# A change to a kernel

A Trainium2 kernel in raw Bass. Each change is traced through the code before it is run; then its result is given, and at the end why.

## The inputs

From the reference program:

~~~python
D_MODEL = 1024
BATCH = 1
SEQ = 512
DEPTH = 1
DEC_BATCH = 8
DEC_SEQ = 1
PAST_LEN = 4096
PAGE_SIZE = 128
HG_HEADS = 8
HG_FDIM = 64
HG_IDIM = 64
HG_W = HG_HEADS * HG_FDIM
HG_IW = HG_HEADS * HG_IDIM
RET_HEADS = 4
RET_DK = 128
RET_DV = 128
RET_QW = RET_HEADS * RET_DK
RET_VW = RET_HEADS * RET_DV
D_FF = 2816
CONV_W = 3
PLE_DIM = 256
CHUNK = 64
ROPE_BASE = 10000.0
EPS = 1e-6
IN_SPLITS = (HG_W, HG_W, HG_IW, HG_IW, RET_QW, RET_QW, RET_VW, RET_VW, D_MODEL, D_MODEL)
IN_COLS = 2 * HG_W + 2 * HG_IW + 2 * RET_QW + 2 * RET_VW + 2 * D_MODEL
kernel_name = 'hybrid_hgrn2_retention_convffn_step'
_drawn_inputs = setup_inputs
def setup_inputs(seed: int = 0) -> dict:
    key = jax.random.key(seed)
    ks = jax.random.split(key, 24)
    def nrm(k, shape, scale):
        return jax.random.normal(k, shape, jnp.float32) * scale
    def gain(k, shape):
        return 1.0 + 0.05 * jax.random.normal(k, shape, jnp.float32)
    return {
        'x_prompt': nrm(ks[0], (BATCH, SEQ, D_MODEL), 1.0),
        'x_sample': nrm(ks[1], (DEC_BATCH, DEC_SEQ, D_MODEL), 1.0),
        'state_hgrn': nrm(ks[2], (DEPTH, DEC_BATCH, HG_HEADS, HG_FDIM, HG_IDIM), 0.5),
        'state_ret': nrm(ks[3], (DEPTH, DEC_BATCH, RET_HEADS, RET_DK, RET_DV), 1.0),
        'state_conv': nrm(ks[4], (DEPTH, DEC_BATCH, CONV_W - 1, D_FF), 1.0),
        'p_prompt': nrm(ks[5], (DEPTH, BATCH, SEQ, PLE_DIM), 1.0),
        'p_sample': nrm(ks[6], (DEPTH, DEC_BATCH, DEC_SEQ, PLE_DIM), 1.0),
        'lb_logits': nrm(ks[7], (DEPTH + 1, HG_W), 0.5),
        'w_in': nrm(ks[8], (DEPTH, D_MODEL, IN_COLS), D_MODEL ** -0.5),
        'g_mix': gain(ks[9], (DEPTH, D_MODEL)),
        'g_hg_out': gain(ks[10], (DEPTH, HG_IW)),
        'g_ret_out': gain(ks[11], (DEPTH, RET_VW)),
        'w_br_hg': nrm(ks[12], (DEPTH, HG_IW, D_MODEL), HG_IW ** -0.5),
        'w_br_ret': nrm(ks[13], (DEPTH, RET_VW, D_MODEL), RET_VW ** -0.5),
        'w_out': nrm(ks[14], (DEPTH, D_MODEL, D_MODEL), D_MODEL ** -0.5),
        'g_ffn': gain(ks[15], (DEPTH, D_MODEL)),
        'w_up': nrm(ks[16], (DEPTH, D_MODEL, 2 * D_FF), D_MODEL ** -0.5),
        'conv_w': nrm(ks[17], (DEPTH, CONV_W, D_FF), CONV_W ** -0.5),
        'conv_b': nrm(ks[18], (DEPTH, D_FF), 0.01),
        'w_down': nrm(ks[19], (DEPTH, D_FF, D_MODEL), D_FF ** -0.5),
        'g_ple': gain(ks[20], (DEPTH, D_MODEL)),
        'w_ple': nrm(ks[21], (DEPTH, PLE_DIM, D_MODEL), PLE_DIM ** -0.5),
        'w_ple_gate': nrm(ks[22], (DEPTH, D_MODEL, D_MODEL), D_MODEL ** -0.5),
        'g_final': gain(ks[23], (D_MODEL,)),
    }
def setup_inputs(seed=0):
    import zlib
    import numpy as np
    out = dict(_drawn_inputs(seed))
    spreads = {}
    factors = {'g_hg_out': 3.11, 'g_ret_out': 3.579, 'conv_b': 8.0, 'g_ple': 26.488}
    for name, (base, spread) in spreads.items():
        noise = np.random.default_rng([zlib.crc32(name.encode()), seed]).standard_normal(out[name].shape)
        drawn = base * np.exp(spread * noise) if base else spread * noise
        out[name] = __import__('jax').numpy.asarray(drawn.astype(out[name].dtype))
    for name, factor in factors.items():
        out[name] = (out[name] * factor).astype(out[name].dtype)
    return out
~~~

## The kernel

This version passes the check below. Parts that the changes do not touch are left out, as marked.

~~~python
import concourse.bass as bass
from concourse import mybir
from contextlib import ExitStack
NT = 512
NS = 8
TT = NT + NS
HT = TT // 2
DM = 1024
DC = DM // 128
CH = 128
NCH = NT // CH
LV = 7
FF = 2816
FC = FF // 128
# ... lines 15 to 21 stand in the diff
M_B, M_C, M_F, M_G = 3, 19, 35, 36
L_C, L_F, L_S, L_H, L_Y = 8, 16, 18, 24, 26
MERGES = LV + 1
class Steps:
    def __init__(self, eng, sem, after=None):
        self.eng, self.sem, self.base, self.k, self.it, self.per = eng, sem, 0, 0, 0, 0
        self.after = after
    def loop(self, it, per):
        self.base, self.k, self.it, self.per = self.base + self.k, 0, it, per
    def end(self, rounds):
        assert self.k == self.per, (self.k, self.per)
        self.base, self.k, self.it, self.per = self.base + rounds * self.per, 0, 0, 0
# ... lines 34 to 39 left out
def hybrid_layer(nc, x_prompt, x_sample, state_hgrn, state_ret, state_conv, p_prompt, p_sample,
# ... lines 41 to 44 left out
    fp, fr, u32 = mybir.dt.float32, mybir.dt.float32r, mybir.dt.uint32
    ALU, ACT = mybir.AluOpType, mybir.ActivationFunctionType
    MUL, ADD, SUB = ALU.mult, ALU.add, ALU.subtract
# ... lines 48 to 51 left out
    wup_v, wdn_v, wpl_v, wpg_v = tiles(w_up), tiles(w_down), tiles(w_ple), tiles(w_ple_gate)
# ... lines 53 to 75 left out
    raw = [r(f"raw{i}", [128, WMAX]) for i in range(2)]
    whi = [r(f"whi{i}", [128, WMAX], fr) for i in range(2)]
    wlo = [r(f"wlo{i}", [128, WMAX], fr) for i in range(2)]
# ... lines 79 to 86 left out
    ones1024 = r("ones1024", [128, 128])
    vc = r("vc", [128, 136])
    lbt = r("lbt", [128, 6, 4])
    eps = r("eps", [128, 1])
    ssx = r("ssx", [128, 8])
    ot = r("ot", [128, 512])
    ident = cst[:, offs["ident"]:offs["ident"] + 128]
# ... lines 94 to 177 left out
    xbh = r("xbh", [128, DC, TT], fr)
    xbl = r("xbl", [128, DC, TT], fr)
    r = Region(H0, 212832)
    hT = r("hT", [128, DC, TT])
    m1 = r("m1", [128, TT])
    m2 = r("m2", [128, TT])
    sqt = r("sqt", [128, TT])
    ssq = r("ssq", [128, TT])
    rstd = r("rstd", [128, TT])
# ... lines 187 to 192 left out
    stT = at("stT", [128, FC, 16], A0 + 40000)
    strow = at("strow", [16, FF], A0 + 48000)
    csr = at("csr", [10, FF], F0)
    r = Region((CST0 + 4 * offs["cos"] + 31) // 32 * 32, CST0 + 4 * NCST + 4 * LV * 64)
    pxh = r("pxh", [128, 2, TT], fr)
# ... lines 198 to 206 stand in the diff
    ctx = ExitStack()
    with ctx:
        def sem(name):
            return ctx.enter_context(nc.semaphore(name))
        acc = [ctx.enter_context(nc.psum_tensor(f"acc{i}", [128, 2, 512], fp)) for i in range(2)]
        lvb = ctx.enter_context(nc.psum_tensor("lvb", [128, 2, 512], fp))
        ob = ctx.enter_context(nc.psum_tensor("ob", [128, 512], fp))
        mb = ctx.enter_context(nc.psum_tensor("mb", [128, 512], fp))
        raw_loaded = [sem(f"raw_loaded{i}") for i in range(2)]
        hi_ready = sem("hi_ready")
        lo_ready = sem("lo_ready")
        lo_half = sem("lo_half")
        part_done = sem("part_done")
        acc_free = [sem(f"acc_free{i}") for i in range(2)]
        lv_full = sem("lv_full")
# ... lines 222 to 224 left out
        lv_free = [sem(f"lv_free{i}") for i in range(2)]
        misc_full = sem("misc_full")
        misc_free = sem("misc_free")
# ... lines 228 to 244 left out
        sig_ready = sem("sig_ready")
# ... lines 246 to 280 left out
        h_new = sem("h_new")
        xb_hi = sem("xb_hi")
        xb_lo = sem("xb_lo")
        ssq_ready = sem("ssq_ready")
# ... lines 285 to 291 left out
        ac_lo = sem("ac_lo")
        cs_ready = sem("cs_ready")
        p_loaded = sem("p_loaded")
        p_full = sem("p_full")
        p_hi = sem("p_hi")
# ... lines 297 to 302 stand in the diff
        stored = sem("stored")
        act_s, dve_s, pool_s = (sem(n) for n in ("act_step", "dve_step", "pool_step"))
        pe_passed, act_passed, dve_passed, pool_passed = (
            sem(n) for n in ("pe_passed", "act_passed", "dve_passed", "pool_passed"))
        def unit(sec, k, it):
            return it * 4 + (SEC[sec][0] + k)
        def parts(sec, k, it, per=4):
            return it * per + (SEC[sec][1] + k)
        def tidx(sec, k, it, per=4):
            return it * (per // 2) + (SEC[sec][2] + k) // 2
        def two(ap):
            return ap.rearrange("p (a b) -> p a b", a=2)
        def ps2(t, lo=0, hi=128):
# ... lines 316 to 321 stand in the diff
            return (ob[:], acc[1][:, 0, :], acc[1][:, 1, :], lvb[:, 0, :], lvb[:, 1, :], mb[:])[j % 6]
        block = ctx.enter_context(nc.Block())
        @block.sync
        def _(sp):
            xp = x_prompt[0].rearrange("(i p) n -> p i n", p=128)
            sp.dma_start(xtok[0:NS, 4, :], x_sample[:, 0, :]).then_inc(x_loaded[4], 16)
            for i in range(NCH):
                sp.dma_start(xtok[:, i, :], xp[:, i, :]).then_inc(x_loaded[i], 16)
            for src, b, row in ((g_mix[0], 0, 8), (lb_logits, 0, 0), (g_ffn[0], 0, 16), (g_ple[0], 0, 24),
                                (g_final, 0, 32), (g_hg_out[0], 0, 40), (g_ret_out[0], 0, 44),
                                (conv_w[0], 1, 0), (conv_b[0], 1, 66)):
# ... lines 333 to 341 stand in the diff
                at0 = 0
                for src in srcs:
                    n = src.shape[1]
                    dst = raw[k % 2][:, at0 * 128:(at0 + n) * 128].rearrange("p (c n) -> p c n", n=128)
                    sp.dma_start(dst, src).then_inc(raw_loaded[k % 2], 16)
                    at0 += n
            for sec, names in (("A", ("hq", "hf")), ("V", ("hi", "hg"))):
                with sp.Fori(0, 2) as it:
                    for k in range(4):
                        load(sec, k, it, [win_v[:, :, it * 2 + (COL[names[k % 2]] + k // 2), :]])
            for b in range(2):
                sp.wait_ge(lv_free[b], 4)
            sp.wait_ge(misc_free, 1)
            sp.dma_start(xt_dram, xstg[:]).then_inc(xt_stored, 16)
            with sp.Fori(0, 4) as it:
                for k, n in enumerate(("rq", "rk", "rv", "rg")):
                    load("B", k, it, [win_v[:, :, it + COL[n], :]])
            with sp.Fori(0, 4) as it:
                for k in range(4):
                    load("C", k, it, [win_v[:, :, it * 2 + (COL["ga" if k % 2 == 0 else "gb"] + k // 2), :]])
            with sp.Fori(0, 2) as it:
                for k in range(4):
                    load("D", k, it, [wbh_v[:, :, it * 4 + k, :], wbr_v[:, :, it * 4 + k, :]])
            sp.wait_ge(h_loaded, 16)
            sp.dma_start(ptok[:, 0:NCH, :], p_prompt[0, 0].rearrange("(i p) n -> p i n", p=128)).then_inc(p_loaded, 16)
            sp.dma_start(ptok[0:NS, 4, :], p_sample[0, :, 0, :]).then_inc(p_loaded, 16)
            sp.dma_start(conv_sample[0, :, 0, :], state_conv[0, :, 1, :]).then_inc(stored, 16)
            with sp.Fori(0, 2) as it:
                for k in range(4):
                    load("E", k, it, [wout_v[:, :, it * 4 + k, :]])
            with sp.Fori(0, 11) as it:
                for k in range(4):
                    load("F", k, it, [wup_v[:, :, it * 2 + (k // 2 + (0 if k % 2 == 0 else FC)), :]])
# ... lines 375 to 392 stand in the diff
                    sp.dma_start(y_sample[:, 0, :], ytok[0:NS, 4, :]).then_inc(stored, 16)
            sp.wait_ge(xt_stored, 16)
            sp.wait_ge(ss_stored, 80)
            sp.wait_ge(rsm_stored, 80)
            sp.wait_ge(stored, 16 * 11)
        @block.tensor
        def _(pe):
            def taken():
                pe.sem_inc(pe_passed, 1)
            def level(n):
                return lvb[:, n % 2, :]
            def wait_level(base, k, it, per):
                pe.wait_ge(lv_free[k % 2], it * (per // 2) + (base + k) // 2)
            def wait_misc(base, k, it, per):
                pe.wait_ge(misc_free, it * per + (base + k))
            def product(sec, k, it, slot, tile, chunks, w0, xh, xl, first=True, last=True, tper=4,
                        wait_unit=True, chunk_wait=None, into=None):
                if wait_unit:
                    pe.wait_ge(hi_ready, unit(sec, k, it) + 1)
                    pe.wait_ge(lo_ready, unit(sec, k, it) + 3)
                if first and into is None:
                    pe.wait_ge(acc_free[tile % 2], tidx(sec, tile, it, tper))
                sums = acc[tile % 2] if into is None else into
                n = len(chunks)
                for i, c in enumerate(chunks):
                    if chunk_wait:
                        chunk_wait(c)
                    w = slice((w0 + i) * 128, (w0 + i + 1) * 128)
                    for q, (wt, xx) in enumerate(((whi, xh), (whi, xl), (wlo, xh))):
                        for b in range(2):
                            mm = pe.matmul(sums[:, b, 0:HT], wt[slot][:, w],
                                           xx[:, c, b * HT:(b + 1) * HT],
                                           start=first and i == 0 and q == 0,
                                           stop=last and i == n - 1 and q == 2)
                if last or len(chunks) == FC // 2:
                    mm.then_inc(part_done, 1)
            C8 = range(DC)
# ... lines 430 to 494 left out
            for it in range(2):
                for k in range(4):
                    if it == 0 and k == 0:
# ... lines 498 to 503 left out
                        product("A", 0, 0, 0, 0, range(2), 0, xah, xal, last=False, wait_unit=False,
                                chunk_wait=columns_split)
                        late_columns()
                        product("A", 0, 0, 0, 0, range(2, DC), 2, xah, xal, first=False, wait_unit=False,
                                chunk_wait=columns_split)
# ... lines 509 to 653 left out
            with pe.Fori(0, 2) as it:
                for k in range(4):
                    product("E", k, it, k % 2, k, C8, 0, xah, xal,
                            chunk_wait=(lambda c: pe.wait_ge(mix_lo, c + 2)) if k == 0 else None)
            def mean_square(n):
                pe.wait_ge(p_lo, 3)
                pe.wait_ge(ssq_ready, 8 * (n + 1) + 1)
                for b in range(2):
                    pe.wait_ge(lv_free[b], (L_F, L_H)[n] // 2)
                    pe.matmul(lvb[:, b, 0:HT], ones1024[:], ssq[:, b * HT:(b + 1) * HT],
                              start=True, stop=True).then_inc(lv_full, 1)
# ... lines 665 to 669 left out
            mm.then_inc(misc_full, 1)
            product("F", 0, 0, 0, 0, C8, 0, xbh, xbl, chunk_wait=lambda c: pe.wait_ge(xb_lo, c + 1))
            mean_square(0)
            for k in range(1, 4):
                product("F", k, 0, k % 2, k, C8, 0, xbh, xbl)
            with pe.Fori(1, 11) as it:
                for k in range(4):
                    product("F", k, it, k % 2, k, C8, 0, xbh, xbl)
            def half_sum(k, it):
                if k < 2:
                    pe.wait_ge(ac_lo, FC // (2 - k) + 1)
                product("G", k, it, k % 2, k // 2, range(11 * (k % 2), 11 * (k % 2) + 11), 0, ach, acl,
                        first=k % 2 == 0, last=k % 2 == 1, tper=2)
            def conv_rows(n):
                pe.wait_ge(lv_free[n % 2], L_S // 2 + n // 2)
                for j in range(4 * n, min(4 * n + 4, FC)):
                    mm = pe.transpose(lvb[0:10, n % 2, (j % 4) * 128:(j % 4 + 1) * 128], cs[:, j, :], ident)
                mm.then_inc(lv_full, 1)
            with pe.Fori(0, 3) as it:
                for k in range(4):
                    half_sum(k, it)
            pe.wait_ge(cs_ready, FC)
            for k in range(4):
                half_sum(k, 3)
# ... lines 694 to 741 stand in the diff
            act.sem_inc(ss_stored, 16)
            act.sem_inc(rsm_stored, 16)
            def taken():
                act.sem_inc(act_passed, 1)
            def hi(sec, k, it, size=None):
                act.wait_ge(raw_loaded[k % 2], it * 64 + 32 * ((SEC[sec][0] + k) // 2 + 1))
                n = size or SIZE[sec]
                act.activation(whi[k % 2][:, 0:n], raw[k % 2][:, 0:n], ACT.Copy).then_inc(hi_ready, 1)
            def done(sec, k, it, per=4):
                act.wait_ge(part_done, parts(sec, k, it, per) + 1)
            def ahead(sec, k, it, nxt=None):
                if k < 2:
                    hi(sec, k + 2, it)
                elif nxt is None:
                    hi(sec, k - 2, it + 1)
                else:
                    hi(nxt, k - 2, 0)
# ... lines 759 to 761 left out
            for q, i in enumerate((4, 0, 1, 2, 3)):
# ... lines 763 to 767 left out
                act.activation(ssx[0:n, i:i + 1], ssx[0:n, i:i + 1], ACT.Sqrt, bias=eps[0:n],
                               scale=1.0 / DM).then_inc(x_root, 1)
# ... lines 770 to 773 left out
            act.activation(xah[:, :, NT:TT], xsm[:], ACT.Copy).then_inc(xa_hi, 1)
            for j in range(DC):
                act.wait_ge(x_tile, j + 1)
                act.activation(xah[:, j, 0:NT], x_bank(j), ACT.Copy,
                               scale=vc[:, 8 + j:9 + j]).then_inc(xa_hi, 1)
# ... lines 779 to 809 left out
            for it in range(2):
                for k in range(4):
# ... lines 812 to 816 left out
                    else:
# ... lines 818 to 820 left out
                        cols = slice(it * 256 + 128 * (k // 2), it * 256 + 128 * (k // 2) + 128)
# ... lines 822 to 833 left out
            def hgrn_chunk(it, last=False):
# ... lines 835 to 843 left out
                for k, scale in ((0, 1.0), (1, KSCALE)):
# ... lines 845 to 847 left out
                    for a, b in ((0, 64), (64, 0)):
                        act.activation(two(xs[k][a:a + 64, :]), ps2(k, b, b + 64), ACT.Copy,
                                       scale=scale).then_inc(swapped, 1)
# ... lines 851 to 956 left out
            def residual(sec, tile, it, per, gain):
# ... lines 958 to 960 left out
                act.activation(xbh[:, j, :], hT[:, j, :], ACT.Copy,
                               scale=vc[:, bass.ds(j + gain, 1)]).then_inc(xb_hi, 1)
            def inverse_rms(n):
                act.wait_ge(lv_full, (L_F, L_H)[n] + 2)
                for b in range(2):
                    act.activation(rstd[:, b * HT:(b + 1) * HT], lvb[:, b, 0:HT], ACT.Sqrt,
                                   bias=eps[:]).then_inc(lv_free[b], 1)
# ... lines 968 to 975 left out
            def ffn(it, nxt=None, first=False):
                for k in range(4):
# ... lines 978 to 980 left out
                    if first and k == 0:
                        act.activation(two(ab[0][:, 2:TT + 2]), ps2(0), ACT.Copy).then_inc(acc_free[0], 1)
                        act.wait_ge(f_first, 1)
                    if k % 2 == 0:
                        act.wait_ge(acc_free[0], tidx("F", k, it) + 1)
                        act.wait_ge(act_ready, it * 2 + (k // 2 + 1))
                        taken()
                        act.activation(cv[:, 0:NT], ab[k // 2][:, 0:NT], ACT.Identity,
                                       scale=vc[:, bass.ds(it * 2 + (48 + k // 2), 1)],
                                       bias=vc[:, bass.ds(it * 2 + (48 + 3 * FC + k // 2), 1)]).then_inc(c_first, 1)
# ... lines 991 to 995 left out
                    else:
                        act.wait_ge(act_ready, it * 2 + (k // 2 + 2))
                        taken()
                        act.activation(ach[:, it * 2 + k // 2, :], gg[:], ACT.Copy).then_inc(ac_hi, 1)
            ffn(0, first=True)
            with act.Fori(1, 10) as it:
                ffn(it)
            ffn(10, "G")
            def down(it, nxt=None):
                for k in range(4):
                    done("G", k, it)
                    ahead("G", k, it, nxt)
                    if k % 2:
                        residual("G", k // 2, it, 2, 24)
                    if nxt and k < 3:
                        w = min(512, FF - 2 * k * 512)
                        act.wait_ge(lv_full, L_S + 2 * k + 1)
                        act.activation(csr[:, 2 * k * 512:2 * k * 512 + w], lvb[0:10, 0, 0:w],
                                       ACT.Copy).then_inc(lv_free[0], 1)
            with act.Fori(0, 3) as it:
                down(it)
# ... lines 1017 to 1052 stand in the diff
        @block.vector
        def _(dve):
            def taken():
                dve.sem_inc(dve_passed, 1)
            step = Steps(dve, dve_s)
            dve.sem_inc(lo_ready, 2)
            for first in (*acc_free, rot_done, f_done, merged, o_free, ah_lo, mix_lo, ac_lo, h_new):
                dve.sem_inc(first, 1)
            def lo(sec, k, it):
                dve.wait_ge(hi_ready, unit(sec, k, it) + 1)
                n = SIZE[sec]
                dve.tensor_tensor(wlo[k % 2][:, 0:n], raw[k % 2][:, 0:n], whi[k % 2][:, 0:n].bitcast(fp),
                                  SUB).then_inc(lo_ready, 1)
            def done(sec, k, it, per=4):
                dve.wait_ge(part_done, parts(sec, k, it, per) + 1)
            def ahead(sec, k, it, nxt=None):
                if k < 2:
                    lo(sec, k + 2, it)
                elif nxt is None:
                    lo(sec, k - 2, it + 1)
                else:
                    lo(nxt, k - 2, 0)
            dve.wait_ge(misc_full, 1)
            dve.tensor_copy(xstg[:, :, NT:TT], mb[:, 0:64].rearrange("p (a b) -> p a b", b=NS)).then_inc(misc_free, 1)
            def x_copy(n):
                dve.wait_ge(lv_full, n + 1)
                h, i = n % 2, n // 2
                dve.tensor_copy(xstg[:, 4 * h:4 * h + 4, i * 128:(i + 1) * 128], m4(lvb[:, h, :])).then_inc(lv_free[h], 1)
            def token_scale(i, q):
                n = 128 if i < 4 else NS
                dve.wait_ge(x_root, q + 1)
                dve.reciprocal(ssx[0:n, i:i + 1], ssx[0:n, i:i + 1]).then_inc(x_scale, 1)
# ... lines 1085 to 1088 left out
            dve.tensor_scalar(dg[0:NS, 0:NS], ident[0:NS, 0:NS], ssx[0:NS, 4:5], float(DM), MUL, MUL).then_inc(x_diag, 1)
# ... lines 1090 to 1105 left out
            def first_lo(h):
                cols = slice(h * 512, h * 512 + 512)
# ... lines 1108 to 1248 left out
            with dve.Fori(0, 4) as it:
# ... lines 1250 to 1277 left out
                cols = qT[:, it, NT:TT], qr[:, it, NT:TT]
# ... lines 1279 to 1313 left out
            def residual(sec, tile, it, per, gain, n):
                j = it * per + tile
                dve.tensor_tensor(two(hT[:, j, :]), ps2(tile), two(hT[:, j, :]), ADD).then_inc(acc_free[tile % 2], 1)
                def low():
                    dve.wait_ge(xb_hi, it * per + (n + tile + 1))
                    dve.scalar_tensor_tensor(xbl[:, j, :], hT[:, j, :], vc[:, bass.ds(j + gain, 1)],
                                             xbh[:, j, :].bitcast(fp), MUL, SUB).then_inc(xb_lo, 1)
# ... lines 1321 to 1328 left out
            with dve.Fori(0, 2) as it:
                for k in range(4):
                    done("E", k, it)
                    low = residual("E", k, it, 4, 16, 0)
                    ahead("E", k, it)
                    low()
            def inverse_rms(n):
                for b in range(2):
                    dve.wait_ge(lv_free[b], (L_F, L_H)[n] // 2 + 1)
                step(dve.reciprocal(rstd[:], rstd[:]))
# ... lines 1339 to 1351 left out
            def ffn(it, nxt=None, first=False):
                for k in range(4):
                    done("F", k, it)
                    j = it * 2 + k // 2
                    if k % 2 == 0:
                        a = ab[k // 2]
                        if first and k == 0:
# ... lines 1359 to 1362 left out
                            dve.tensor_tensor(a[:, 2:TT + 2], a[:, 2:TT + 2], rstd[:], MUL).then_inc(f_first, 1)
                            dve.wait_ge(f_first, 1)
                        else:
                            dve.tensor_tensor(two(a[:, 2:TT + 2]), ps2(k), two(rstd[:]), MUL).then_inc(acc_free[0], 1)
# ... lines 1367 to 1372 left out
                        dve.scalar_tensor_tensor(cv[:, 0:NT], a[:, 2:NT + 2], w2, cv[:, 0:NT], MUL,
                                                 ADD).then_inc(c_ready, 1)
                    else:
                        dve.wait_ge(ac_lo, it * 2 + (k // 2 + 1))
                        dve.tensor_tensor(two(gg[:]), ps2(k), two(rstd[:]), MUL).then_inc(acc_free[1], 1)
                        ahead("F", k, it, nxt)
                        dve.wait_ge(ac_hi, it * 2 + (k // 2 + 1))
                        dve.tensor_tensor(acl[:, j, :], gg[:], ach[:, j, :].bitcast(fp), SUB).then_inc(ac_lo, 1)
            ffn(0, first=True)
            with dve.Fori(1, 10) as it:
                step.loop(it - 1, 4)
                ffn(it)
            step.end(9)
            ffn(10, "G")
            def down(it, nxt=None):
                for k in range(4):
                    done("G", k, it)
                    if k % 2:
                        low = residual("G", k // 2, it, 2, 24, 8)
                    ahead("G", k, it, nxt)
                    if k % 2:
                        low()
                    if nxt and k < 3:
                        n = 2 * k + 1
                        w = min(512, FF - n * 512)
                        dve.wait_ge(lv_full, L_S + n + 1)
                        dve.tensor_copy(csr[:, n * 512:n * 512 + w], lvb[0:10, 1, 0:w]).then_inc(lv_free[1], 1)
# ... lines 1400 to 1440 stand in the diff
                                  None, MUL)
                dve.tensor_scalar(ytok[0:n, i, from_sbuf:], last, rt[0:n, i:i + 1], None, MUL).then_inc(y_scaled[1], 1)
        @block.gpsimd
        def _(pool):
            def taken():
                pool.sem_inc(pool_passed, 1)
            step = Steps(pool, pool_s, taken)
            for first in (act_ready, ssq_ready):
                pool.sem_inc(first, 1)
            for t, v in ((ones128, 1.0 / 128), (ones1024, 1.0 / DM), (eps, EPS), (ssx, 1.0), (sbd, 0.0), (one, 1.0)):
# ... lines 1451 to 1454 left out
            def first_level(c):
                step(pool.tensor_tensor(lk[0][:], one[:].unsqueeze(2).broadcast_to([128, 4, CH]), chunk(fT, c), SUB))
# ... lines 1457 to 1522 left out
            with pool.Fori(0, 4) as it:
# ... lines 1524 to 1528 left out
                pool.tensor_tensor(qd[:], qst[:], m4(qdec), MUL).then_inc(staged, 1)
                pool.tensor_copy(qs8[:], qr[:, it, NT:TT]).then_inc(smp_staged, 1)
                outer(kr[:, it, NT:TT], 128, it * 32 + (4 * 32 + 32))
            def squares(j, n):
                pool.wait_ge(ssq_ready, j + (n + 1))
                taken()
                step(pool.tensor_tensor(sqt[:], hT[:, j, :], hT[:, j, :], MUL))
                pool.tensor_tensor(ssq[:], ssq[:], sqt[:], ADD).then_inc(ssq_ready, 1)
            pool.wait_ge(acc_free[0], tidx("E", 0, 0) + 1)
            step(pool.memset(ssq[:], 0.0))
            with pool.Fori(0, 2) as it:
                step.loop(it, 4)
                for k in range(4):
                    pool.wait_ge(acc_free[k % 2], tidx("E", k, it) + 1)
                    taken()
                    squares(it * 4 + k, 0)
            step.end(2)
            pool.wait_ge(f_first, 1)
            with pool.Fori(0, 11) as it:
                for k in range(2):
                    pool.wait_ge(acc_free[0], tidx("F", 2 * k, it) + 1)
                    taken()
                    pool.tensor_copy(cs[:, it * 2 + k, :], ab[k][:, NT:TT + 2]).then_inc(cs_ready, 1)
                    pool.wait_ge(acc_free[1], tidx("F", 2 * k + 1, it) + 1)
                    pool.wait_ge(gelu_ready, it * 2 + (k + 1))
                    pool.tensor_tensor(gg[:], gg[:], cv[:], MUL).then_inc(act_ready, 1)
            pool.wait_ge(acc_free[0], tidx("G", 0, 0, 2) + 1)
            step(pool.memset(ssq[:], 0.0))
            with pool.Fori(0, 4) as it:
                step.loop(it, 2)
                for k in range(2):
                    pool.wait_ge(acc_free[k], tidx("G", k, it, 2) + 1)
# ... lines 1561 to 1574 stand in the diff
    gamma = 1.0 - 2.0 ** (-5.0 - np.arange(4))
    inv = (f32(10000.0) ** (-np.arange(0, 128, 2, dtype=f32) / f32(128))).astype(f32)
    pos = np.concatenate([np.arange(512, dtype=f32), np.full(8, 4096.0, f32)])
    ang = (pos[None, :] * inv[:, None]).astype(f32).astype(np.float64)
    t = np.arange(128)
    s_, t_ = t[:, None], t[None, :]
    tables = {
        "ident": np.eye(128),
# ... lines 1583 to 1626 left out
~~~

## The check

Each version is built for the chip and then run in the instruction-level simulator with its race detector on. The run must end, and the outputs must be finite and agree with the reference within bounds. A version can fail by a data race, a semaphore race, a deadlock, NaN or inf, wrong values, a read of memory that it has not written, or a refusal by the build. The simulator fills memory that was never written with NaN and refuses most reads of bytes that still belong to an earlier tile.

## Change 1, to the kernel above

~~~diff
--- before.py
+++ after.py
@@ -15,7 +15,8 @@
 PD = 256
 EPS = 1e-6
 WMAX = FC // 2 * 128
-YSPLIT = 384
+YSPLIT = 448
+HSPLIT = (256, TT - 256)
 SEC = dict(A=(0, 0, 2), V=(8, 8, 10), B=(16, 16, 18), C=(32, 32, 34), D=(48, 48, 50), E=(56, 64, 66),
            F=(64, 72, 74), G=(108, 116, 118), H=(124, 132, 126))
 SIZE = dict(A=1024, V=1024, B=1024, C=1024, D=1024, E=1024, F=1024, G=WMAX, H=1280)
@@ -198,9 +199,10 @@
     pxl = r("pxl", [128, 2, TT], fr)
     r = Region(A0, B0)
     ptok = at("ptok", [128, 5, PD], F0)
-    tg = r("tg", [128, TT])
-    sgg = r("sgg", [128, TT])
-    tp = r("tp", [128, TT])
+    tg = [r(f"tg{i}", [128, HSPLIT[1]]) for i in range(2)]
+    sgg = [r(f"sgg{i}", [128, HSPLIT[1]]) for i in range(2)]
+    tp = [r(f"tp{i}", [128, HSPLIT[1]]) for i in range(2)]
+    wlh = [r(f"wlh{i}", [128, 1280], fr) for i in range(DC - 2)]
     yT = r("yT", [128, DC, TT])
     ytok = r("ytok", [128, 5, DM])
     rt = r("rt", [128, 5])
@@ -297,6 +299,7 @@
         p_lo = sem("p_lo")
         y_ready = sem("y_ready")
         ys_taken = sem("ys_taken")
+        y_half = sem("y_half")
         y_scaled = [sem(f"y_scaled{i}") for i in range(2)]
         rt_ready = sem("rt_ready")
         sq_last = sem("sq_last")
@@ -316,6 +319,8 @@
             return acc[t % 2][lo:hi, :, 0:HT]
         def m4(ap):
             return ap.rearrange("p (a b) -> p a b", a=4)
+        def tokens(n):
+            return slice(0, HSPLIT[0]) if n < DC else slice(HSPLIT[0], TT)
         def state(h2):
             return sbd[64 * h2:64 * h2 + 64, :, 64 * h2:64 * h2 + 64]
         def x_bank(j):
@@ -333,9 +338,12 @@
                 rows = src.rearrange("(c p) -> c p", p=128) if len(src.shape) == 1 \
                     else src.rearrange("i (c p) -> (i c) p", p=128)
                 sp.dma_start(vrow[row:row + rows.shape[0], b, :], rows).then_inc(vec_loaded, 16)
-            def load(sec, k, it, srcs):
+            def load(sec, k, it, srcs, low=True):
                 u = unit(sec, k, it)
-                sp.wait_ge(lo_ready, u + 1)
+                if low:
+                    sp.wait_ge(lo_ready, u + 1)
+                else:
+                    sp.wait_ge(hi_ready, u - 1)
                 if len(srcs) == 1:
                     n = (srcs[0].shape[1] + 1) // 2
                     srcs = [srcs[0][:, 0:n], srcs[0][:, n:]]
@@ -375,18 +383,20 @@
             with sp.Fori(0, 4) as it:
                 for k in range(4):
                     load("G", k, it, [wdn_v[:, FC // 2 * (k % 2):FC // 2 * (k % 2 + 1), it * 2 + k // 2, :]])
-            for it in range(2):
-                for k in range(4):
-                    load("H", k, it, [wpg_v[:, :, it * 4 + k, :], wpl_v[:, :, it * 4 + k, :]])
-                if it == 0:
+            for n in range(2 * DC):
+                load("H", n, 0, [wpg_v[:, :, n % DC, :], wpl_v[:, :, n % DC, :]], low=n < DC + 2)
+                if n == 3:
                     for b in range(2):
                         sp.wait_ge(lv_free[b], L_H // 2)
                     sp.dma_start(conv_prompt[0, 0], csr[0:2, :]).then_inc(stored, 16)
                     sp.dma_start(conv_sample[0, :, 1, :], csr[2:10, :]).then_inc(stored, 16)
             yp = y_prompt[0].rearrange("(i p) n -> p i n", p=128)
             for i in range(5):
-                for b in range(2):
-                    sp.wait_ge(y_scaled[b], i + 1)
+                if i < 2:
+                    sp.wait_ge(y_half, i + 1)
+                else:
+                    for b in range(2):
+                        sp.wait_ge(y_scaled[b], i - 1)
                 if i < NCH:
                     sp.dma_start(yp[:, i, :], ytok[:, i, :]).then_inc(stored, 16)
                 else:
@@ -694,48 +704,63 @@
                 if k < 3:
                     conv_rows(2 * k)
                     conv_rows(2 * k + 1)
-            def wait_bank(n):
-                pe.wait_ge(lv_free[n % 2], L_Y // 2 + n // 2)
-            def y_tile(j, n):
-                pe.wait_ge(y_ready, j + 1)
-                pe.wait_ge(ys_taken, j // 4)
-                pe.transpose(ob[0:NS, (j % 4) * 128:(j % 4 + 1) * 128], yT[:, j, NT:TT], ident)
-                wait_bank(n)
-                for i in range(NCH):
-                    mm = pe.transpose(lvb[:, n % 2, i * 128:(i + 1) * 128], yT[:, j, i * 128:(i + 1) * 128], ident)
-                mm.then_inc(lv_full, 1)
-            for j in range(DC):
-                it, k = j // 4, j % 4
-                if j == 0:
-                    def wait_tile(c):
-                        if c == 7:
-                            mean_square(1)
-                        pe.wait_ge(xb_lo, 8 + c + 1)
-                if j == 1:
-                    for b in range(2):
-                        pe.wait_ge(lv_free[b], L_Y // 2)
-                product("H", k, it, k % 2, 2 * k, C8, 0, xbh, xbl, tper=8,
-                        chunk_wait=wait_tile if j == 0 else None, into=lvb if j == 1 else None)
-                product("H", k, it, k % 2, 2 * k + 1, range(2), 8, pxh, pxl, tper=8, wait_unit=False)
-                if j == 2:
-                    pe.wait_ge(acc_free[0], tidx("H", 2, 0, 8) + 1)
-                if j in (2, 4, 6):
-                    y_tile(j - 2, j - 2)
-                    y_tile(j - 1, j - 1)
-                if j == DC - 1:
-                    y_tile(6, 6)
-            def token_sums(t, last):
-                for i in (0, 4, 1, 2, 3):
+            def gate_half(n):
+                h, j = n // DC, n % DC
+                low = wlo[j] if j < 2 else wlh[j - 2]
+                pe.wait_ge(hi_ready, unit("H", n, 0) + 1)
+                if h == 0:
+                    pe.wait_ge(lo_ready, unit("H", n, 0) + 3)
+                for a, chunks, w0, xh, xl in ((0, DC, 0, xbh, xbl), (1, 2, DC, pxh, pxl)):
+                    pe.wait_ge(acc_free[a], SEC["H"][2] // 2 + max(n - 1, 0))
+                    for c in range(chunks):
+                        if n == 0 and a == 0:
+                            if c == 7:
+                                mean_square(1)
+                            pe.wait_ge(xb_lo, 8 + c + 1)
+                        w = slice((w0 + c) * 128, (w0 + c + 1) * 128)
+                        for q, (wt, xx) in enumerate(((whi[n % 2], xh), (whi[n % 2], xl), (low, xh))):
+                            mm = pe.matmul(acc[a][:, n % 2, 0:HSPLIT[h]], wt[:, w], xx[:, c, tokens(n)],
+                                           start=c == 0 and q == 0, stop=c == chunks - 1 and q == 2)
+                    mm.then_inc(part_done, 1)
+            def y_pair(q, only=(0, 1)):
+                h, p = q // 4, q % 4
+                for jj in only:
+                    j = 2 * p + jj
+                    pe.wait_ge(y_ready, h * DC + j + 1)
+                    if jj == 0:
+                        pe.wait_ge(lv_free[q % 2], L_Y // 2 + q // 2)
+                    for i in range(2):
+                        at0 = i * 256 + jj * 128
+                        mm = pe.transpose(lvb[:, q % 2, at0:at0 + 128],
+                                          yT[:, j, h * 256 + i * 128:h * 256 + (i + 1) * 128], ident)
+                    if h == 1:
+                        pe.wait_ge(ys_taken, j // 4)
+                        mm = pe.transpose(ob[0:NS, (j % 4) * 128:(j % 4 + 1) * 128], yT[:, j, NT:TT], ident)
+                if 1 in only:
+                    mm.then_inc(lv_full, 1)
+            def token_sums(t, cols, first=True, last=True):
+                for i, at0 in cols:
                     n = 128 if i < 4 else NS
-                    mm = pe.matmul(mb[0:n, i:i + 1], t[:, i * 128:i * 128 + n], ones1024[:, 0:1],
-                                   start=not last and i == 0, stop=last and i == 3)
+                    mm = pe.matmul(mb[0:n, i:i + 1], t[:, at0:at0 + n], ones1024[:, 0:1],
+                                   start=first and i == cols[0][0], stop=last and i == cols[-1][0])
                 return mm
-            pe.wait_ge(ssq_ready, 24)
-            wait_misc(M_G, 0, 0, 0)
-            token_sums(ssq, False)
+            for n in range(2 * DC):
+                gate_half(n)
+                if n % DC and n % 2 == 0:
+                    y_pair(n // DC * 4 + n % DC // 2 - 1)
+                if n == DC:
+                    y_pair(3)
+                if n == DC + 2:
+                    pe.wait_ge(ssq_ready, 17 + DC)
+                    wait_misc(M_G, 0, 0, 0)
+                    token_sums(ssq, ((0, 0), (1, 128))).then_inc(misc_full, 1)
+            pe.wait_ge(ssq_ready, 17 + 2 * DC - 1)
+            wait_misc(M_G, 1, 0, 0)
+            token_sums(ssq, ((2, 256), (4, NT), (3, 384)), last=False)
+            y_pair(7, only=(0,))
             pe.wait_ge(sq_last, 1)
-            token_sums(tg, True).then_inc(misc_full, 1)
-            y_tile(7, 7)
+            token_sums(tg[0], ((2, 0), (4, 256), (3, 128)), first=False).then_inc(misc_full, 1)
+            y_pair(7, only=(1,))
         @block.scalar
         def _(act):
             step = Steps(act, act_s)
@@ -1017,36 +1042,44 @@
             down(3, "H")
             inverse_rms(1)
             act.activation(ssx[:, 6:7], eps[:], ACT.Sigmoid)
-            def y_copy(j, n):
-                act.wait_ge(lv_full, L_Y + n + 1)
-                act.activation(ytok[:, 0:NCH, j * 128:(j + 1) * 128], m4(lvb[:, 0, :]), ACT.Copy)\
-                    .then_inc(lv_free[0], 1)
-            for j in range(DC):
-                it, k = j // 4, j % 4
-                if j == 0:
-                    done("H", 1, 0, 8)
-                    ahead("H", 0, 0)
-                done("H", 2 * k, it, 8)
-                act.wait_ge(acc_free[0], tidx("H", 2 * k, it, 8) + 1)
-                act.activation(sgg[:], tg[:], ACT.Sigmoid).then_inc(sig_ready, 1)
-                if j == DC - 1:
+            def y_copy(q):
+                act.wait_ge(lv_full, L_Y + q + 1)
+                act.activation(ytok[:, 0:2, q * 256:(q + 1) * 256], two(lvb[:, q % 2, :]), ACT.Copy)\
+                    .then_inc(lv_free[q % 2], 1)
+            def half_done(n, k):
+                act.wait_ge(part_done, SEC["H"][1] + 2 * n + k + 1)
+            for n in range(2 * DC):
+                w = HSPLIT[n // DC]
+                if n == 0:
+                    half_done(0, 1)
+                    hi("H", 2, 0)
+                if n == DC + 4:
+                    act.wait_ge(misc_full, M_G + 1)
+                    act.activation(rt[:, 0:2], mb[:, 0:2], ACT.Sqrt, bias=eps[:]).then_inc(misc_free, 1)
+                half_done(n, 0)
+                act.wait_ge(acc_free[0], SEC["H"][2] // 2 + n + 1)
+                if n > 1:
+                    act.wait_ge(acc_free[1], SEC["H"][2] // 2 + n - 1)
+                act.activation(sgg[n % 2][:, 0:w], tg[n % 2][:, 0:w], ACT.Sigmoid).then_inc(sig_ready, 1)
+                if n == 2 * DC - 1:
                     act.activation(ssx[:, 5:6], eps[:], ACT.Sqrt)
-                done("H", 2 * k + 1, it, 8)
-                if 0 < j < DC - 2:
-                    ahead("H", k, it)
-                act.wait_ge(h_new, j + 2)
-                act.activation(yT[:, j, :], hT[:, j, :], ACT.Copy, scale=vc[:, 32 + j:33 + j]).then_inc(y_ready, 1)
-                if j in (2, 4, 6):
-                    y_copy(j - 2, j - 2)
-                if j == DC - 1:
-                    y_copy(6, 6)
-            act.wait_ge(misc_full, M_G + 1)
-            act.activation(rt[:, 0:4], mb[:, 0:4], ACT.Sqrt, bias=eps[:])
+                half_done(n, 1)
+                if 0 < n < 2 * DC - 2:
+                    hi("H", n + 2, 0)
+                act.wait_ge(h_new, n + 2)
+                act.activation(yT[:, n % DC, tokens(n)], hT[:, n % DC, tokens(n)], ACT.Copy,
+                               scale=vc[:, 32 + n % DC:33 + n % DC]).then_inc(y_ready, 1)
+                if n in (2, 4, 6):
+                    y_copy(n // 2 - 1)
+                if n == DC:
+                    y_copy(3)
+            act.wait_ge(misc_full, M_G + 2)
+            act.activation(rt[:, 2:4], mb[:, 2:4], ACT.Sqrt, bias=eps[:])
             act.activation(rt[0:NS, 4:5], mb[0:NS, 4:5], ACT.Sqrt, bias=eps[0:NS]).then_inc(misc_free, 1)
-            act.wait_ge(rt_ready, 1)
-            act.wait_ge(lv_free[1], L_Y // 2 + 3)
+            act.wait_ge(rt_ready, 2)
+            act.wait_ge(lv_free[0], L_Y // 2 + 4)
             act.wait_ge(ys_taken, 1)
-            for i in range(5):
+            for i in (2, 3, 4):
                 n = 128 if i < 4 else NS
                 act.activation(ytok[0:n, i, 0:YSPLIT], ytok[0:n, i, 0:YSPLIT], ACT.Copy,
                                scale=rt[0:n, i:i + 1]).then_inc(y_scaled[0], 1)
@@ -1400,41 +1433,65 @@
             with dve.Fori(0, 3) as it:
                 down(it)
             down(3, "H")
-            inverse_rms(1)
-            def y_copy(j, n):
-                dve.wait_ge(lv_full, L_Y + n + 1)
-                dve.tensor_copy(ytok[:, 0:NCH, j * 128:(j + 1) * 128], m4(lvb[:, 1, :])).then_inc(lv_free[1], 1)
-            for j in range(DC):
-                it, k = j // 4, j % 4
-                done("H", 2 * k, it, 8)
-                gate = lvb[:, :, 0:HT] if j == 1 else ps2(0)
-                dve.tensor_tensor(two(tg[:]), gate, two(rstd[:]), MUL).then_inc(acc_free[0], 1)
-                done("H", 2 * k + 1, it, 8)
-                if j == 0:
-                    ahead("H", 0, 0)
-                dve.wait_ge(sig_ready, 12 + j + 1)
-                dve.wait_ge(h_new, j + 1)
-                dve.tensor_tensor(two(tp[:]), ps2(1), two(sgg[:]), MUL).then_inc(acc_free[1], 1)
-                dve.wait_ge(acc_free[1], tidx("H", 2 * k + 1, it, 8) + 1)
-                dve.tensor_tensor(hT[:, j, :], hT[:, j, :], tp[:], ADD).then_inc(h_new, 1)
-                if 0 < j < DC - 2:
-                    ahead("H", k, it)
-                if j and j % 2 == 0:
-                    y_copy(j - 1, j - 1)
-                if j == 4:
+            def y_copy(q):
+                dve.wait_ge(lv_full, L_Y + q + 1)
+                dve.tensor_copy(ytok[:, 2:4, (q - 4) * 256:(q - 3) * 256], two(lvb[:, q % 2, :]))\
+                    .then_inc(lv_free[q % 2], 1)
+            def half_done(n, k):
+                dve.wait_ge(part_done, SEC["H"][1] + 2 * n + k + 1)
+            def low(n):
+                dve.wait_ge(hi_ready, unit("H", n, 0) + 1)
+                dve.tensor_tensor(wlh[n - 2][:], raw[n % 2][:, 0:1280], whi[n % 2][:, 0:1280].bitcast(fp),
+                                  SUB).then_inc(lo_ready, 1)
+            for b in range(2):
+                dve.wait_ge(lv_free[b], L_H // 2 + 1)
+            step(dve.reciprocal(rstd[:, 0:HSPLIT[0]], rstd[:, 0:HSPLIT[0]]))
+            for n in range(2 * DC):
+                w, j = HSPLIT[n // DC], n % DC
+                half_done(n, 0)
+                if n > 1:
+                    dve.wait_ge(sig_ready, 12 + n - 1)
+                dve.tensor_tensor(tg[n % 2][:, 0:w], acc[0][:, n % 2, 0:w], rstd[:, tokens(n)],
+                                  MUL).then_inc(acc_free[0], 1)
+                if n == 0:
+                    low(2)
+                half_done(n, 1)
+                dve.wait_ge(sig_ready, 12 + n + 1)
+                dve.wait_ge(h_new, max(n, 1))
+                dve.tensor_tensor(tp[n % 2][:, 0:w], acc[1][:, n % 2, 0:w], sgg[n % 2][:, 0:w],
+                                  MUL).then_inc(acc_free[1], 1)
+                if n == 2 * DC - 1:
+                    dve.wait_ge(acc_free[1], SEC["H"][2] // 2 + n + 1)
+                    dve.tensor_tensor(hT[:, j, tokens(n)], hT[:, j, tokens(n)], tp[n % 2][:, 0:w],
+                                      ADD).then_inc(h_new, 1)
+                if 0 < n < DC - 2:
+                    low(n + 2)
+                if n == 5:
+                    step(dve.reciprocal(rstd[:, HSPLIT[0]:TT], rstd[:, HSPLIT[0]:TT]))
+                if n == DC + 4:
+                    dve.wait_ge(misc_free, M_G + 1)
+                    dve.reciprocal(rt[:, 0:2], rt[:, 0:2]).then_inc(rt_ready, 1)
+                    dve.wait_ge(rt_ready, 1)
+                    dve.wait_ge(lv_free[1], L_Y // 2 + 2)
+                    for i in range(2):
+                        dve.tensor_scalar(ytok[:, i, :], ytok[:, i, :], rt[:, i:i + 1], None, MUL).then_inc(y_half, 1)
+                if n in (DC + 2, DC + 4, DC + 6):
+                    y_copy(4 + j // 2 - 1)
+                if n == DC + 4:
                     dve.tensor_copy(ytok[0:NS, 4, 0:512], ob[0:NS, :]).then_inc(ys_taken, 1)
-            dve.wait_ge(h_new, DC + 1)
-            dve.tensor_tensor(tg[:], hT[:, DC - 1, :], hT[:, DC - 1, :], MUL).then_inc(sq_last, 1)
-            dve.wait_ge(misc_free, M_G + 1)
-            dve.reciprocal(rt[:, 0:4], rt[:, 0:4])
+            dve.wait_ge(h_new, 2 * DC + 1)
+            last = tokens(2 * DC - 1)
+            dve.tensor_tensor(tg[0][:], hT[:, DC - 1, last], hT[:, DC - 1, last], MUL).then_inc(sq_last, 1)
+            dve.wait_ge(misc_free, M_G + 2)
+            dve.reciprocal(rt[:, 2:4], rt[:, 2:4])
             dve.reciprocal(rt[0:NS, 4:5], rt[0:NS, 4:5]).then_inc(rt_ready, 1)
-            dve.wait_ge(rt_ready, 1)
+            dve.wait_ge(rt_ready, 2)
             dve.wait_ge(lv_free[0], L_Y // 2 + 4)
             dve.wait_ge(lv_full, L_Y + 8)
-            for i in range(5):
+            for i in (2, 3, 4):
                 n = 128 if i < 4 else NS
                 if i < 4:
-                    last, from_sbuf = lvb[:, 1, i * 128:(i + 1) * 128], 896
+                    last, from_sbuf = lvb[:, 1, (i - 2) * 256:(i - 1) * 256], 768
                 else:
                     last, from_sbuf = ob[0:NS, :], 512
                 dve.tensor_scalar(ytok[0:n, i, YSPLIT:from_sbuf], ytok[0:n, i, YSPLIT:from_sbuf], rt[0:n, i:i + 1],
@@ -1561,14 +1618,18 @@
                     taken()
                     squares(it * 2 + k, 8)
             step.end(4)
-            pool.wait_ge(h_new, 2)
-            step(pool.memset(ssq[:], 0.0))
-            with pool.Fori(0, DC - 1) as it:
-                step.loop(it, 1)
-                pool.wait_ge(h_new, it + 2)
-                taken()
-                squares(it, 16)
-            step.end(DC - 1)
+            for n in range(2 * DC - 1):
+                j, w = n % DC, HSPLIT[n // DC]
+                pool.wait_ge(acc_free[1], SEC["H"][2] // 2 + n + 1)
+                if n == 0:
+                    step(pool.memset(ssq[:], 0.0))
+                taken()
+                pool.tensor_tensor(hT[:, j, tokens(n)], hT[:, j, tokens(n)], tp[n % 2][:, 0:w], ADD).then_inc(h_new, 1)
+                pool.wait_ge(h_new, n + 2)
+                pool.wait_ge(ssq_ready, 17 + n)
+                taken()
+                step(pool.tensor_tensor(sqt[:, 0:w], hT[:, j, tokens(n)], hT[:, j, tokens(n)], MUL))
+                pool.tensor_tensor(ssq[:, tokens(n)], ssq[:, tokens(n)], sqt[:, 0:w], ADD).then_inc(ssq_ready, 1)
 def shape_tables():
     import numpy as np
     f32 = np.float32
~~~

### Trace

1. Hunks in order.
   - `YSPLIT` becomes 448; `HSPLIT = (256, 264)` is new.
   - `tg`, `sgg`, `tp` become pairs of [128, 264]; six `wlh` tiles [128, 1280] are added in `Region(A0, B0)`.
   - Semaphore `y_half` and helper `tokens(n)` are added.
   - SP: `load` gains `low`; H has 16 loads; the first two output rows wait on `y_half`.
   - PE: `gate_half`, `y_pair` and a two-stage `token_sums` on acc, lvb, ob, mb.
   - ACT: 16 half steps, `y_copy` 0..3, an early `rt[:, 0:2]`.
   - DVE: 16 half steps, `low(2..7)`, `y_copy` 4..6, early scaling of rows 0 and 1.
   - Pool: takes over the hT add for n = 0..14, plus the squares.

2. Space. The list is 6 x 1056 = 6336, wlh 30720, yT 16640, ytok 20480, rt 20: 74196 bytes, up from 43380. `B0 - A0` is in omitted lines, so the total cannot be compared. `strow` already reaches A0 + 48000 + 11264 = 59264. Whether `F0` (csr, ptok) lies past B0 is not printed either. Both stay as residual risk.

3. Weight loads. H units are 124 + n. `lo_ready` starts at 2, so the lo of unit u brings it to u + 3. H lows are units 0 and 1 (from `down(3, "H")`), `low(2)` at n=0, and `low(3..7)` at n=1..5: maximum 134. `load` with n=9 waits for 133 + 1 = 134, which is reached. For n=10, `sp.wait_ge(hi_ready, u - 1)` is 133, the hi of n=8; that unit has no lo reader of `raw[0]`. n=8 and 9 still wait for the lows of 6 and 7. Closed.

4. Could `whi` be overwritten under a reader? `hi("H", n + 2, 0)` follows `half_done(n, 1)`, so PE is through with unit n. The DVE low of unit n also reads `whi[n%2]`; hi(n+2) needs load n+2, which waits for that low while n < 8. ACT issues hi 2 at n=0 and 3..15 at n=1..13. Raw counts use (124+n)//2+1, two 16-increments per load, and the parity agrees. The second half reuses `wlo[0]`, `wlo[1]` and `wlh`, none rewritten; `load` takes `n % DC`, so the low parts belong to the same weights.

5. Acc banks. acc_free stands at 63 on entry (126 // 2). PE waits for 63 + max(n-1, 0): n=0 and 1 wait 63, n=2 waits 64 (n=0 read), n=15 waits 77 (n=13 read). Each half uses bank n%2 of acc[0] and acc[1], at most 264 fp32 in a 512-word bank. DVE reads bank n%2 while PE may fill the other, so no two engines share a bank. part_done starts at 132 and `132 + 2n + k + 1` matches two increments per n.

6. Double buffers. tg: DVE waits sig_ready 12+n-1, which is sigmoid n-2. sgg: ACT waits acc_free[1] >= 63+n-1, the tp product n-2. tp: DVE waits h_new >= n, which is Pool's add n-2 since h_new starts at 1. All three close with exact counts.

7. h_new has two incrementing engines: Pool for n=0..14, DVE for n=15. Can DVE's increment meet a wait for 16 before Pool's add 14 lands? DVE waits only h_new >= 15 directly. But it also waits sig_ready >= 28, sigmoid 15, and ACT issues that after its `act.wait_ge(h_new, n + 2)` at n=14, value 16. DVE cannot have incremented yet, so 16 came from Pool. The order is Pool 14, ACT, DVE 15. ACT's 17 and DVE's 17 need both. Closed.

8. Pool. n=0 waits acc_free[1] >= 64; DVE issued tp(0) after `half_done(0, 1)`, behind mean_square(1) on PE, so the memset of ssq does not run under that read. Add n, wait h_new n+2, wait ssq_ready 17+n, square into sqt with a step, add: ssq_ready 18+n. The sqt reuse is covered by the wait for the previous add. hT's xbh and xbl readers precede through DVE's xb_hi wait and program order.

9. Row sums. At n=10 PE waits ssq_ready 25 (n=0..7) and reads columns 0..255, while Pool touches 256..519 only. `start` at i=0 clears the bits of the mb bank; i=1 overwrites clear bits. misc_full goes to 37; ACT at n=12 reads `mb[:, 0:2]` and brings misc_free to 37; the second group waits for that 37. Its `start` at i=2 clears bits, not data, as the Trainium skill's PSUM page states, and mb columns 0 and 1 are already read. It waits ssq_ready 32, which n=14 gives, then `tg[0]` offsets 0, 256, 128 add tokens 256, 512, 384 for j=7 onto set bits. DVE's `sq_last` write to tg[0] follows sigmoid 14. Values are complete.

10. Transposes. lv_full enters at 26 and lv_free at 13 per bank. q=0,1,2 run at n=2,4,6; q=3 at 8; q=4,5,6 at 10,12,14; q=7 last. y_pair(4) waits lv_free[0] >= 15: copies 0 and 2. y_pair(7) waits lv_free[1] >= 16: copies 1, 3, 5. The switch from ACT to DVE increments is ordered through those PE waits and lv_full. Bank layout i*256 + jj*128 fits `two(...)` with 256 columns at q*256. The final DVE reads of bank 1 take (i-2)*256 into columns 768..1023, correct for q=7.

11. ob. y_pair(5) at n=12 ends in the ob transpose for j=3, and lv_full 32 is attached to it. DVE copies ob after `y_copy(5)` and increments ys_taken; j=4 at n=14 waits for it. No cycle: DVE n=12 needs PE up to n=12 and ACT's misc_free, which needs only PE n=10.

12. Early scaling. DVE waits rt_ready 1 and lv_free[1] 15 (copies 1 and 3). Copies 0 and 2 were waited by PE before y_pair(4), whose lv_full DVE took at n=10. Rows 0 and 1 are scaled whole and y_half reaches 2; SP waits 1, 2, then y_scaled 1, 2, 3 for i=2, 3, 4. ACT takes columns 0:448; DVE takes 448:768 (448:512 for samples) from SBUF and the rest from PSUM. The pieces are disjoint and cover the row. ACT's source columns from copies 4 and 5 precede DVE's final `rt_ready` reciprocal on DVE's strict FIFO queue.

13. rstd. DVE waits lv_free[b] >= 13, inverts columns 0:256 with a step, and inverts 256:520 at n=5, before n=8 reads them. Each half is inverted once.

14. First-trip deadlock check. DVE at n=0 runs `low(2)`, waiting for hi 2; ACT issues that after `half_done(0, 1)`, which PE reaches needing only acc_free 63, xb_lo 16 and p_lo. PE n=2 waits lo_ready 129, which `low(2)` gives. The chain advances.

15. Weighing. Every printed count closes. The riskiest new access is the shared h_new count at n=14/15, closed by `act.wait_ge(h_new, n + 2)` standing before sigmoid 15. What remains is the unseen size of A0..B0 and the placement of F0, against 31 KB of growth. The forecast is a pass.

Verdict before the run: it passes the check (chance of passing: 82 in 100).

### Result

The version passed the check.

## Why change 1 passed

A near version deadlocked:

~~~text
DeadlockException: Deadlock detected!
simulate(): machine quiescent with 10 timeline(s) still parked — deadlock:
  Core 0: DVE waits for ACT, ACT waits for PE, PE waits for DVE.
  The program has branches, so an instruction said to be still to come may never run.
  Core 0: DVE is stuck at I-7065 (EventSemaphore, just before kernel.py:1448): lv_free0 (Sem112) is 12 and must be >= 13. ACT I-5570 (Activation, kernel.py:991) would add 1, but ACT is stuck at it; 4 more instructions would add to it.
[cut]
~~~

From that version to this one:

~~~diff
--- before.py
+++ after.py
@@ -712,5 +712,5 @@
                     pe.wait_ge(lo_ready, unit("H", n, 0) + 3)
                 for a, chunks, w0, xh, xl in ((0, DC, 0, xbh, xbl), (1, 2, DC, pxh, pxl)):
-                    pe.wait_ge(acc_free[a], SEC["H"][2] + max(n - 1, 0))
+                    pe.wait_ge(acc_free[a], SEC["H"][2] // 2 + max(n - 1, 0))
                     for c in range(chunks):
                         if n == 0 and a == 0:
@@ -1058,7 +1058,7 @@
                     act.activation(rt[:, 0:2], mb[:, 0:2], ACT.Sqrt, bias=eps[:]).then_inc(misc_free, 1)
                 half_done(n, 0)
-                act.wait_ge(acc_free[0], SEC["H"][2] + n + 1)
+                act.wait_ge(acc_free[0], SEC["H"][2] // 2 + n + 1)
                 if n > 1:
-                    act.wait_ge(acc_free[1], SEC["H"][2] + n - 1)
+                    act.wait_ge(acc_free[1], SEC["H"][2] // 2 + n - 1)
                 act.activation(sgg[n % 2][:, 0:w], tg[n % 2][:, 0:w], ACT.Sigmoid).then_inc(sig_ready, 1)
                 if n == 2 * DC - 1:
@@ -1462,5 +1462,5 @@
                                   MUL).then_inc(acc_free[1], 1)
                 if n == 2 * DC - 1:
-                    dve.wait_ge(acc_free[1], SEC["H"][2] + n + 1)
+                    dve.wait_ge(acc_free[1], SEC["H"][2] // 2 + n + 1)
                     dve.tensor_tensor(hT[:, j, tokens(n)], hT[:, j, tokens(n)], tp[n % 2][:, 0:w],
                                       ADD).then_inc(h_new, 1)
@@ -1621,5 +1621,5 @@
             for n in range(2 * DC - 1):
                 j, w = n % DC, HSPLIT[n // DC]
-                pool.wait_ge(acc_free[1], SEC["H"][2] + n + 1)
+                pool.wait_ge(acc_free[1], SEC["H"][2] // 2 + n + 1)
                 if n == 0:
                     step(pool.memset(ssq[:], 0.0))
~~~

The count most easily broken is the one PE waits on when it enters section H. `SEC["H"]` is (124, 132, 126), and its third number counts tiles over both accumulators. Each `acc_free[a]` therefore stands at 126 // 2 = 63 there, including the initial increment from DVE. `pe.wait_ge(acc_free[a], SEC["H"][2] // 2 + max(n - 1, 0))` asks for 63 at n=0 and n=1, then 64, up to 77 at n=15, always matching the reads through unit n-2.

The near version asked for 126 at n=0. `mean_square(1)` runs inside `gate_half(0)` at c == 7, after that wait, so it never ran and `lv_full` did not reach L_H + 2 = 26. The ACT `inverse_rms(1)` stopped before its Sqrt, which is the likely identity of I-5570. DVE then sat at `dve.wait_ge(lv_free[b], L_H // 2 + 1)` with 12 where 13 is needed, as the message prints. DVE is also the engine that would raise `acc_free`, which closes the printed cycle DVE, ACT, PE. The other three changed places (ACT, the last DVE add, Pool) held the same doubled base.

The rule comes from the code: a wait must use the count of its own semaphore.

On a chip. No chip run of this version is shown, and a pass in the simulator leaves that open.

The trace in hindsight. The forecast was right. Step 5 decided it: entry 63, 64 at n=2, 77 at n=15, all recounted. Step 14 is false in "needing only acc_free 63, xb_lo 16 and p_lo": PE also needs `hi_ready` 125, `lo_ready` 127, `ssq_ready` 17 and `lv_free` 12; the chain still advances. Step 12 rests copy 5 on "DVE's strict FIFO queue", ahead of the `rt_ready` increment that ACT awaits. A second chain is `lv_free[1]` 16, awaited by `y_pair(7, only=(0,))` before the `tg[0]` row sums, then `misc_full` 38, which ACT awaits. Step 11 is false in "needs only PE n=10": that holds for `misc_full` 37, but ACT reaches the Sqrt only after its n=11 step, so its `misc_free` also needs PE n=11 (`half_done(11, 1)`) and `h_new` 13; there is still no cycle. Step 8 rests the last `xbl` reads of hT on program order ahead of the `acc_free[1]` increment that Pool awaits; PE's wait for `xb_lo` 16 before the `part_done` that DVE awaits closes them too. Step 2 rested on left-out lines; the pass settles the build's space doubt and, in the simulator, the placement of `F0`.

To carry over. When a per-tile helper is replaced by hand-written semaphore thresholds, recompute the base for each semaphore: a tile count shared by two alternating accumulators must be halved before it is compared with either one's free count.
